# Regrouping and re-pacing the modulation-weight streaming (column groups, load-ahead, background tracks)

A Trainium2 kernel in Tile, reviewed for correctness before it was run.

## The reference

~~~python
import math
import jax, jax.numpy as jnp
from jax import lax
import numpy as np
D_MODEL = 1024
BATCH = 1
SEQ = 128
DEPTH = 2
DEC_BATCH = 1
DEC_SEQ = 256
PAST_LEN = 128
GRID_W = 64
D_FF = 2816
S5_WIDTH = 512
S5_GROUP = 16
S5_GROUPS = S5_WIDTH // S5_GROUP
S5_STATE = 64
CONV_WIDTH = 256
CONV_K = 31
SG_WIDTH = 256
SG_CHUNK = 128
SG_HEADS = 4
SG_HEAD_DIM = SG_WIDTH // SG_HEADS
N_BRANCH = 3
IN_COLS = S5_WIDTH + 2 * CONV_WIDTH + 2 * SG_WIDTH
N_MOD = 9
EPS = 1e-6
kernel_name = 'hybrid_s5_conv_sgmlp_diffusion_step'
def _rmsnorm(x, g):
    xf = x.astype(jnp.float32)
    y = xf * lax.rsqrt(jnp.mean(xf * xf, axis=-1, keepdims=True) + EPS)
    return (y * g.astype(jnp.float32)).astype(x.dtype)
def _layernorm(x, g, b):
    xf = x.astype(jnp.float32)
    mu = jnp.mean(xf, axis=-1, keepdims=True)
    var = jnp.mean(jnp.square(xf - mu), axis=-1, keepdims=True)
    y = (xf - mu) * lax.rsqrt(var + EPS)
    return (y * g.astype(jnp.float32) + b.astype(jnp.float32)).astype(x.dtype)
def _swiglu(h, w1, w2):
    g, u = jnp.split(h @ w1, 2, axis=-1)
    return (jax.nn.silu(g) * u) @ w2
def _cmul(ar, ai, br, bi):
    return ar * br - ai * bi, ar * bi + ai * br
def _ssm_combine(e1, e2):
    a1r, a1i, b1r, b1i = e1
    a2r, a2i, b2r, b2i = e2
    ar, ai = _cmul(a2r, a2i, a1r, a1i)
    br, bi = _cmul(a2r, a2i, b1r, b1i)
    return ar, ai, br + b2r, bi + b2i
def _s5_direction(u, a_re, a_im, log_dt, b_re, b_im, c_re, c_im, h0, reverse):
    f32 = jnp.float32
    a_re = a_re.astype(f32); a_im = a_im.astype(f32)
    b_re = b_re.astype(f32); b_im = b_im.astype(f32)
    c_re = c_re.astype(f32); c_im = c_im.astype(f32)
    dt = jnp.exp(log_dt.astype(f32))[:, None]
    mag = jnp.exp(a_re * dt)
    abar_r, abar_i = mag * jnp.cos(a_im * dt), mag * jnp.sin(a_im * dt)
    den = a_re * a_re + a_im * a_im
    nr, ni = abar_r - 1.0, abar_i
    qr = (nr * a_re + ni * a_im) / den
    qi = (ni * a_re - nr * a_im) / den
    bbar_r = qr[..., None] * b_re - qi[..., None] * b_im
    bbar_i = qr[..., None] * b_im + qi[..., None] * b_re
    bu_r = jnp.einsum('gph,blgh->blgp', bbar_r, u)
    bu_i = jnp.einsum('gph,blgh->blgp', bbar_i, u)
    first = -1 if reverse else 0
    ir, ii = _cmul(abar_r, abar_i, h0[..., 0].astype(f32), h0[..., 1].astype(f32))
    bu_r = bu_r.at[:, first].add(ir)
    bu_i = bu_i.at[:, first].add(ii)
    ar = jnp.broadcast_to(abar_r, bu_r.shape)
    ai = jnp.broadcast_to(abar_i, bu_i.shape)
    _, _, sr, si = lax.associative_scan(_ssm_combine, (ar, ai, bu_r, bu_i), reverse=reverse, axis=1)
    y = jnp.einsum('ghp,blgp->blgh', c_re, sr) - jnp.einsum('ghp,blgp->blgh', c_im, si)
    last = 0 if reverse else -1
    h_final = jnp.stack([sr[:, last], si[:, last]], axis=-1)
    return y, h_final
def _s5_branch(z, P, l, h0):
    bn, L, _ = z.shape
    zf = z.astype(jnp.float32)
    u = zf.reshape(bn, L, S5_GROUPS, S5_GROUP)
    ys, hs = [], []
    for d, rev in ((0, False), (1, True)):
        y, hT = _s5_direction(u, P['s5_a_re'][l, d], P['s5_a_im'][l, d], P['s5_log_dt'][l, d],
                              P['s5_b_re'][l, d], P['s5_b_im'][l, d],
                              P['s5_c_re'][l, d], P['s5_c_im'][l, d], h0[:, d], rev)
        ys.append(y)
        hs.append(hT)
    y = (ys[0] + ys[1]).reshape(bn, L, S5_WIDTH) + P['s5_d'][l].astype(jnp.float32) * zf
    y = jax.nn.gelu(y)
    y = y * jax.nn.sigmoid(y @ P['s5_w_glu'][l].astype(jnp.float32))
    return y.astype(z.dtype), jnp.stack(hs, axis=1)
def _conv_branch(z, P, l):
    a, b = jnp.split(z, 2, axis=-1)
    g = a * jax.nn.sigmoid(b)
    w = P['conv_w'][l].astype(g.dtype)[:, None, :]
    y = lax.conv_general_dilated(g, w, window_strides=(1,), padding=[(CONV_K // 2, CONV_K // 2)],
                                 dimension_numbers=('NWC', 'WIO', 'NWC'),
                                 feature_group_count=CONV_WIDTH)
    y = y + P['conv_b'][l]
    y = _layernorm(y, P['conv_ln_g'][l], P['conv_ln_b'][l])
    return jax.nn.silu(y)
def _sgmlp_branch(z, P, l):
    bn, L, _ = z.shape
    z = jax.nn.gelu(z)
    u, v = jnp.split(z, 2, axis=-1)
    v = _layernorm(v, P['sg_ln_g'][l], P['sg_ln_b'][l])
    v = v.reshape(bn, L // SG_CHUNK, SG_CHUNK, SG_HEADS, SG_HEAD_DIM)
    s = jnp.einsum('hqk,bnkhc->bnqhc', P['sg_w'][l], v) + P['sg_b'][l].T[None, None, :, :, None]
    return u * s.reshape(bn, L, SG_WIDTH)
def _mixer(h, P, l, h0):
    z = h @ P['w_in'][l]
    z_a, z_b, z_c = jnp.split(z, [S5_WIDTH, S5_WIDTH + 2 * CONV_WIDTH], axis=-1)
    y_a, h_final = _s5_branch(z_a, P, l, h0)
    y_b = _conv_branch(z_b, P, l)
    y_c = _sgmlp_branch(z_c, P, l)
    gates = jax.nn.sigmoid(h @ P['w_gate'][l] + P['b_gate'][l])
    g_a, g_b, g_c = jnp.split(gates, N_BRANCH, axis=-1)
    merged = (g_a * (y_a @ P['w_br_a'][l]) + g_b * (y_b @ P['w_br_b'][l])
              + g_c * (y_c @ P['w_br_c'][l]))
    return merged @ P['w_out'][l], h_final
def _layer(x, cond, P, l, h0):
    mod = (jax.nn.silu(cond) @ P['w_mod'][l] + P['b_mod'][l]).reshape(cond.shape[0], N_MOD, 1, D_MODEL)
    sh1, sc1, gt1, sh2, sc2, gt2, sh3, sc3, gt3 = [mod[:, i] for i in range(N_MOD)]
    h = _rmsnorm(x, P['norm_g'][l, 0]) * (1.0 + sc1) + sh1
    x = x + 0.5 * gt1 * _swiglu(h, P['ffn_w1'][l, 0], P['ffn_w2'][l, 0])
    h = _rmsnorm(x, P['norm_g'][l, 1]) * (1.0 + sc2) + sh2
    y, h_final = _mixer(h, P, l, h0)
    x = x + gt2 * y
    h = _rmsnorm(x, P['norm_g'][l, 2]) * (1.0 + sc3) + sh3
    x = x + 0.5 * gt3 * _swiglu(h, P['ffn_w1'][l, 1], P['ffn_w2'][l, 1])
    return x, h_final
def _grid_pos_embed(n_tokens, dim):
    rows = n_tokens // GRID_W
    rr, cc = jnp.meshgrid(jnp.arange(rows, dtype=jnp.float32), jnp.arange(GRID_W, dtype=jnp.float32), indexing='ij')
    quarter = dim // 4
    omega = 1.0 / (10000.0 ** (jnp.arange(quarter, dtype=jnp.float32) / quarter))
    def emb(p):
        ang = p.reshape(-1)[:, None] * omega[None, :]
        return jnp.concatenate([jnp.sin(ang), jnp.cos(ang)], axis=-1)
    return jnp.concatenate([emb(rr), emb(cc)], axis=-1)
def setup_inputs(seed: int = 0) -> dict:
    key = jax.random.key(seed)
    ks = jax.random.split(key, 40)
    f32 = jnp.float32
    def nrm(k, shape, s):
        return jax.random.normal(k, shape, f32) * s
    n_idx = jnp.arange(S5_STATE, dtype=f32)
    s5a = (DEPTH, 2, S5_GROUPS, S5_STATE)
    s5b = (DEPTH, 2, S5_GROUPS, S5_STATE, S5_GROUP)
    s5c = (DEPTH, 2, S5_GROUPS, S5_GROUP, S5_STATE)
    return {
        'x_prompt': nrm(ks[0], (BATCH, SEQ, D_MODEL), 1.0),
        'x_sample': nrm(ks[1], (DEC_BATCH, DEC_SEQ, D_MODEL), 1.0),
        'state_ssm': nrm(ks[2], (DEC_BATCH, DEPTH, 2, S5_GROUPS, S5_STATE, 2), 0.1),
        'c': nrm(ks[3], (DEC_BATCH, D_MODEL), 1.0),
        'c_ctx': nrm(ks[4], (D_MODEL,), 1.0),
        'w_mod': nrm(ks[5], (DEPTH, D_MODEL, N_MOD * D_MODEL), 0.5 * D_MODEL ** -0.5),
        'b_mod': nrm(ks[6], (DEPTH, N_MOD * D_MODEL), 0.02),
        'norm_g': 1.0 + nrm(ks[7], (DEPTH, 3, D_MODEL), 0.02),
        'ffn_w1': nrm(ks[8], (DEPTH, 2, D_MODEL, 2 * D_FF), D_MODEL ** -0.5),
        'ffn_w2': nrm(ks[9], (DEPTH, 2, D_FF, D_MODEL), D_FF ** -0.5),
        'w_in': nrm(ks[10], (DEPTH, D_MODEL, IN_COLS), D_MODEL ** -0.5),
        'w_gate': nrm(ks[11], (DEPTH, D_MODEL, N_BRANCH * D_MODEL), D_MODEL ** -0.5),
        'b_gate': nrm(ks[12], (DEPTH, N_BRANCH * D_MODEL), 0.02),
        's5_a_re': -0.5 + nrm(ks[13], s5a, 0.01),
        's5_a_im': math.pi * n_idx + nrm(ks[14], s5a, 0.01),
        's5_log_dt': jax.random.uniform(ks[15], (DEPTH, 2, S5_GROUPS), f32, math.log(1e-3), math.log(1e-1)),
        's5_b_re': nrm(ks[16], s5b, (2 * S5_GROUP) ** -0.5),
        's5_b_im': nrm(ks[17], s5b, (2 * S5_GROUP) ** -0.5),
        's5_c_re': nrm(ks[18], s5c, S5_STATE ** -0.5),
        's5_c_im': nrm(ks[19], s5c, S5_STATE ** -0.5),
        's5_d': nrm(ks[20], (DEPTH, S5_WIDTH), 1.0),
        's5_w_glu': nrm(ks[21], (DEPTH, S5_WIDTH, S5_WIDTH), S5_WIDTH ** -0.5),
        'w_br_a': nrm(ks[22], (DEPTH, S5_WIDTH, D_MODEL), S5_WIDTH ** -0.5),
        'conv_w': nrm(ks[23], (DEPTH, CONV_K, CONV_WIDTH), CONV_K ** -0.5),
        'conv_b': nrm(ks[24], (DEPTH, CONV_WIDTH), 0.02),
        'conv_ln_g': 1.0 + nrm(ks[25], (DEPTH, CONV_WIDTH), 0.02),
        'conv_ln_b': nrm(ks[26], (DEPTH, CONV_WIDTH), 0.02),
        'w_br_b': nrm(ks[27], (DEPTH, CONV_WIDTH, D_MODEL), CONV_WIDTH ** -0.5),
        'sg_ln_g': 1.0 + nrm(ks[28], (DEPTH, SG_WIDTH), 0.02),
        'sg_ln_b': nrm(ks[29], (DEPTH, SG_WIDTH), 0.02),
        'sg_w': nrm(ks[30], (DEPTH, SG_HEADS, SG_CHUNK, SG_CHUNK), SG_CHUNK ** -0.5),
        'sg_b': 1.0 + nrm(ks[31], (DEPTH, SG_HEADS, SG_CHUNK), 0.02),
        'w_br_c': nrm(ks[32], (DEPTH, SG_WIDTH, D_MODEL), SG_WIDTH ** -0.5),
        'w_out': nrm(ks[33], (DEPTH, D_MODEL, D_MODEL), D_MODEL ** -0.5),
        'final_g': 1.0 + nrm(ks[34], (D_MODEL,), 0.02),
    }
def reference(x_prompt, x_sample, state_ssm, c, c_ctx, w_mod, b_mod, norm_g, ffn_w1, ffn_w2,
              w_in, w_gate, b_gate, s5_a_re, s5_a_im, s5_log_dt, s5_b_re, s5_b_im, s5_c_re, s5_c_im,
              s5_d, s5_w_glu, w_br_a, conv_w, conv_b, conv_ln_g, conv_ln_b, w_br_b,
              sg_ln_g, sg_ln_b, sg_w, sg_b, w_br_c, w_out, final_g):
    P = dict(w_mod=w_mod, b_mod=b_mod, norm_g=norm_g, ffn_w1=ffn_w1, ffn_w2=ffn_w2,
             w_in=w_in, w_gate=w_gate, b_gate=b_gate, s5_a_re=s5_a_re, s5_a_im=s5_a_im,
             s5_log_dt=s5_log_dt, s5_b_re=s5_b_re, s5_b_im=s5_b_im, s5_c_re=s5_c_re, s5_c_im=s5_c_im,
             s5_d=s5_d, s5_w_glu=s5_w_glu, w_br_a=w_br_a, conv_w=conv_w, conv_b=conv_b,
             conv_ln_g=conv_ln_g, conv_ln_b=conv_ln_b, w_br_b=w_br_b, sg_ln_g=sg_ln_g,
             sg_ln_b=sg_ln_b, sg_w=sg_w, sg_b=sg_b, w_br_c=w_br_c, w_out=w_out)
    xc = x_prompt
    h_zero = jnp.zeros((x_prompt.shape[0], 2, S5_GROUPS, S5_STATE, 2), jnp.float32)
    ctx_states = []
    for l in range(DEPTH):
        xc, h_final = _layer(xc, c_ctx[None, :], P, l, h_zero)
        ctx_states.append(h_final)
    y_prompt = _rmsnorm(xc, final_g)
    new_state_ssm = jnp.stack(ctx_states, axis=1)
    xs = x_sample + _grid_pos_embed(x_sample.shape[1], D_MODEL).astype(x_sample.dtype)[None]
    for l in range(DEPTH):
        xs, _ = _layer(xs, c, P, l, state_ssm[:, l])
    y_sample = _rmsnorm(xs, final_g)
    return (y_prompt, y_sample, new_state_ssm)
_first_inputs = setup_inputs
def setup_inputs(seed=0):
    import zlib
    import numpy as np
    out = dict(_first_inputs(seed))
    spreads = {}
    factors = {'state_ssm': 7.45,
     'norm_g': 3.028,
     'b_gate': 8.0,
     's5_a_re': 4.46,
     's5_c_re': 5.996,
     's5_c_im': 6.057,
     'conv_b': 8.0,
     'conv_ln_g': 8.0,
     'conv_ln_b': 8.0,
     'sg_ln_g': 8.0,
     'sg_ln_b': 8.0,
     'sg_b': 8.0,
     'final_g': 2.823}
    for name, (base, spread) in spreads.items():
        noise = np.random.default_rng([zlib.crc32(name.encode()), seed]).standard_normal(out[name].shape)
        drawn = base * np.exp(spread * noise) if base else spread * noise
        out[name] = __import__('jax').numpy.asarray(drawn.astype(out[name].dtype))
    for name, factor in factors.items():
        out[name] = (out[name] * factor).astype(out[name].dtype)
    return out
_narrow_inputs = setup_inputs
def setup_inputs(seed=0):
    out = dict(_narrow_inputs(seed))
    wider = {'s5_a_re': 4.75,
     'conv_ln_g': 9.83,
     'conv_ln_b': 10.3,
     'sg_ln_g': 3.16,
     'sg_ln_b': 3.28,
     'sg_b': 3.29,
     'final_g': 3.14}
    for name, times in wider.items():
        mean = out[name].mean()
        out[name] = (mean + times * (out[name] - mean)).astype(out[name].dtype)
    return out
_drawn_inputs = setup_inputs
def setup_inputs(seed=0):
    import zlib
    import numpy as np
    out = dict(_drawn_inputs(seed))
    spreads = {}
    factors = {}
    for name, (base, spread) in spreads.items():
        noise = np.random.default_rng([zlib.crc32(name.encode()), seed]).standard_normal(out[name].shape)
        drawn = base * np.exp(spread * noise) if base else spread * noise
        out[name] = __import__('jax').numpy.asarray(drawn.astype(out[name].dtype))
    for name, factor in factors.items():
        out[name] = (out[name] * factor).astype(out[name].dtype)
    return out
~~~

## The kernel before

This version passed the check below.

Parts that the change does not touch are left out, as marked.

~~~python
import math
from collections import deque
from functools import partial
from contextlib import ExitStack, nullcontext
import concourse.bass as bass
import concourse.tile as tile
from concourse import mybir
from concourse._compat import with_exitstack
from concourse.masks import make_identity
F32 = mybir.dt.float32
F32R = mybir.dt.float32r
I32 = mybir.dt.int32
AF = mybir.ActivationFunctionType
ALU = mybir.AluOpType
PSUM = bass.MemoryType.PSUM
DRAM = bass.MemoryType.DRAM
P = 128
DEPTH = 2
D = 1024
KD = D // P
NCTX = 128
NLAT = 256
NT = NCTX + NLAT
NX = NT + 2
SEGS = ((0, 0, NCTX), (1, NCTX, NT))
GRID_W = 64
DFF = 2816
FT = DFF // P
CHUNKS = ((0, 8), (8, 16), (16, 22))
NMOD = 9
EPS = 1e-6
G = 32
H = 16
PS = 64
TC = 8
CC = NCTX // TC
CL = NLAT // TC
NCH = CC + CL
EC = CC + 1
EL = CL + 1
NE = EC + EL
CONV_K = 31
PADW = CONV_K // 2
CW = NT + 3 * PADW
CO = CW - 2 * PADW
WU = 1024
MG = 2048
TWO_PI = 2.0 * math.pi
GELU_A = 0.044715
GELU_S = 2.0 * math.sqrt(2.0 / math.pi)
@with_exitstack
def hybrid_step(ctx: ExitStack, tc: tile.TileContext, I, pos_r, pos_c, y_prompt, y_sample, new_state):
    nc = tc.nc
    act, dve, pool, pe = nc.scalar, nc.vector, nc.gpsimd, nc.tensor
    ctx.enter_context(tc.manual_schedule(engines={mybir.EngineType.PE}))
    cst = ctx.enter_context(tc.tile_pool(name="cst", bufs=1))
    wrp = ctx.enter_context(tc.tile_pool(name="wrp", bufs=3))
    whp = ctx.enter_context(tc.tile_pool(name="whp", bufs=3))
    hp = ctx.enter_context(tc.tile_pool(name="hp", bufs=1))
    ap_ = ctx.enter_context(tc.tile_pool(name="ap", bufs=9))
    tp = ctx.enter_context(tc.tile_pool(name="tp", bufs=2))
    mx = ctx.enter_context(tc.tile_pool(name="mx", bufs=1))
    sp = ctx.enter_context(tc.tile_pool(name="sp", bufs=1))
    ps_mm = ctx.enter_context(tc.tile_pool(name="ps_mm", bufs=4, space=PSUM))
    ps_ax = ctx.enter_context(tc.tile_pool(name="ps_ax", bufs=2, space=PSUM))
    ps_tb = ctx.enter_context(tc.tile_pool(name="ps_tb", bufs=2, space=PSUM))
    drm = ctx.enter_context(tc.tile_pool(name="drm", bufs=1, space=DRAM))
    def mm_bank():
        return ps_mm.tile([P, 512], F32, tag="mm", name="mm")
    def ax_bank():
        return ps_ax.tile([P, 512], F32, tag="ax", name="ax")
    def tb_bank():
        return ps_tb.tile([P, 512], F32, tag="tb", name="tb")
    def tmp(name, n=NT):
        if n <= 16:
            return tp.tile([P, n], F32, tag="tiny", name=name, bufs=8)
        return tp.tile([P, n], F32, tag="t", name=name, bufs=8)
    def c4(shape, name):
        return sp.tile(shape, F32, tag="c4", name=name, bufs=5)
    def c3(shape, name):
        return sp.tile(shape, F32, tag="c3", name=name, bufs=5)
    def c2(shape, name):
        return sp.tile(shape, F32, tag="c2", name=name, bufs=7)
    def m6(shape, name, dt=F32):
        return mx.tile(shape, dt, tag="m6", name=name, bufs=4)
    def s1(shape, name):
        return sp.tile(shape, F32, tag="s1", name=name, bufs=7)
    def tt(out, a, b, op, eng=None):
        (eng or dve).tensor_tensor(out, a, b, op=op)
    def mul(out, a, b, eng=None):
        tt(out, a, b, ALU.mult, eng)
    def add(out, a, b, eng=None):
        tt(out, a, b, ALU.add, eng)
    def sub(out, a, b, eng=None):
        tt(out, a, b, ALU.subtract, eng)
    def ts_(out, a, s1, s2=None, op0=ALU.mult, op1=None):
        if s2 is None:
            dve.tensor_scalar(out, a, s1, None, op0=op0)
        else:
            dve.tensor_scalar(out, a, s1, s2, op0=op0, op1=op1)
# ... lines 101 to 105 left out
    ident = cst.tile([P, P], F32, tag="ident", name="ident")
    make_identity(nc, ident)
    ones = cst.tile([P, P], F32, tag="ones", name="ones")
    pool.memset(ones, 1.0)
    eps_t = cst.tile([P, 1], F32, tag="eps", name="eps_t")
    pool.memset(eps_t, EPS)
    def transpose(out, in_, rows):
        pe.transpose(out, in_, ident[:rows, :rows])
    early = {"on": True}
    def ahead():
        return nullcontext() if early["on"] else tc.high_priority()
    def wraw(src, kt, ncol):
        raw = wrp.tile([P, WU], F32, tag="wr", name="wr")
        with ahead():
            nc.sync.dma_start(
                raw[:, : kt * ncol].rearrange("p (k c) -> p k c", c=ncol),
                src.rearrange("(k p) c -> p k c", p=P),
            )
        return raw
    def emit_unit(src, later=None):
        kt, ncol = src.shape[0] // P, src.shape[1]
        raw = wraw(src, kt, ncol)
        n = kt * ncol
        hi = whp.tile([P, WU], F32R, tag="wh", name="wh")
        lo = whp.tile([P, WU], F32R, tag="wl", name="wl")
        if later is None:
            with (ahead() if early["on"] else tc.high_priority(10)):
                split(raw[:, :n], hi[:, :n], lo[:, :n])
        else:
            act.activation(hi[:, :n], raw[:, :n], AF.Copy)
            for a in (slice(0, ncol), slice(ncol, n)):
                later.append(partial(sub, lo[:, a], raw[:, a], hi[:, a].bitcast(F32)))
        return (
            hi[:, :n].rearrange("p (k c) -> p k c", c=ncol),
            lo[:, :n].rearrange("p (k c) -> p k c", c=ncol),
        )
    LOOK = 2
# ... lines 143 to 145 left out
    def prefetch(i):
        while len(ready) <= min(i, len(seq) - 1):
            ready.append(emit_unit(seq[len(ready)]))
    def next_unit(src):
        i = state["i"]
# ... lines 151 to 153 left out
        u = ready[i]
        ready[i] = None
        return u
    def proj_srcs(srcs):
        n = srcs[0].shape[0] // P
        return [s[k0 * P : k1 * P, :] for k0, k1 in kparts(n) for s in srcs]
    def mm3(out, w, x, k, cols, first, last):
        wh, wl = w
        xh, xl = x
        pe.matmul(out, wh[:, k, cols], xh, start=first, stop=False)
        pe.matmul(out, wh[:, k, cols], xl, start=False, stop=False)
        pe.matmul(out, wl[:, k, cols], xh, start=False, stop=last)
        if small:
            for fn in small.popleft():
# ... lines 168 to 175 left out
    tracks = []
    def track(gen, rate, start=0):
        tracks.append([gen, rate, -start * rate])
    def tick():
# ... lines 180 to 194 left out
    def kparts(n):
        return [(k, min(k + 4, n)) for k in range(0, n, 4)]
    def proj(srcs, xs, nt=NT, kfirst=False, between=None):
        n = srcs[0].shape[0] // P
        out = [(mm_bank(), mm_bank()) for _ in srcs]
        for k0, k1 in kparts(n):
            for s, o in zip(srcs, out):
                u = next_unit(s[k0 * P : k1 * P, :])
                if kfirst:
                    order = [(k, m) for k in range(k0, k1) for m in range(2)]
                else:
                    order = [(k, m) for m in range(2) for k in range(k0, k1)]
                for k, m in order:
                    mm3(o[m][:, :nt], u, xs[k], k - k0, mcols(m), k == 0, k == n - 1)
                    if between and m:
                        between()
                tick()
        return out if len(srcs) > 1 else out[0]
    x = [cst.tile([P, NT], F32, tag=f"x{k}", name=f"x{k}") for k in range(KD)]
    tok = {}
    def load_tokens():
        posr = tmp("posr", 4 * (NLAT // GRID_W)).rearrange("p (k r) -> p k r", k=4)
        posc = tmp("posc", 4 * GRID_W).rearrange("p (k c) -> p k c", k=4)
        raws = []
        for t in range(3):
            raw = c4([P, D], "xraw")
            src = I["x_prompt"][0] if t == 0 else I["x_sample"][0, (t - 1) * P : t * P, :]
            nc.sync.dma_start(raw, src)
            raws.append(raw)
        nc.scalar.dma_start(posr, pos_r)
        nc.scalar.dma_start(posc, pos_c)
        tok["x"] = raws, posr, posc
    def tokens(k):
        raws, posr, posc = tok["x"]
        b = mm_bank()
        for t in range(3):
            transpose(b[:, t * P : (t + 1) * P], raws[t][:, k * P : (k + 1) * P], P)
        act.activation(x[k][:, :NCTX], b[:, :NCTX], AF.Copy)
        xv = x[k][:, NCTX:].rearrange("p (r c) -> p r c", c=GRID_W)
        bv = b[:, NCTX:NT].rearrange("p (r c) -> p r c", c=GRID_W)
        nr = NLAT // GRID_W
        if k < 4:
            pv = posr[:, k, :].unsqueeze(2).to_broadcast([P, nr, GRID_W])
        else:
            pv = posc[:, k - 4, :].unsqueeze(1).to_broadcast([P, nr, GRID_W])
        add(xv, bv, pv)
    pv_t = []
    bm_t = []
    def vector_rows(l, q):
        rows = tmp("rows", P)
# ... lines 245 to 263 left out
    def load_vectors(l, rows, rows2):
        b = ax_bank()
        transpose(b[:, :P], rows, P)
        pv = cst.tile([P, P], F32, tag=f"pv{l}", name=f"pv{l}")
        act.activation(pv, b[:, :P], AF.Copy)
        pv_t.append(pv)
        b = ax_bank()
        transpose(b[:, :76], rows2, 76)
        bm = cst.tile([P, 76], F32, tag=f"bm{l}", name=f"bm{l}")
        act.activation(bm, b[:, :76], AF.Copy)
        bm_t.append(bm)
    def svec(l, i):
        return bm_t[l][:, 72 + i : 73 + i]
    silu_c = cst.tile([P, KD, 32], F32, tag="silu_c", name="silu_c")
    def cond_rows():
        pool.memset(silu_c, 0.0)
        crow = tmp("crow", P)[:16, :]
        nc.scalar.dma_start(crow[0:8, :], I["c_ctx"].rearrange("(k p) -> k p", p=P))
        nc.scalar.dma_start(crow[8:16, :], I["c"][0].rearrange("(k p) -> k p", p=P))
        return crow
    def load_cond(crow):
        b = ax_bank()
        transpose(b[:, :16], crow, 16)
        for s in range(2):
            act.activation(silu_c[:, :, s], b[:, 8 * s : 8 * s + 8], AF.Silu)
    mod_t = [cst.tile([P, 72, 2], F32, tag=f"mod{l}", name=f"mod{l}") for l in range(DEPTH)]
    sc_t = [[cst.tile([P, KD, 2], F32, tag=f"sc{l}{i}", name=f"sc{l}{i}") for i in range(3)] for l in range(DEPTH)]
    gt_t = [[cst.tile([P, KD, 2], F32, tag=f"gt{l}{i}", name=f"gt{l}{i}") for i in range(3)] for l in range(DEPTH)]
    def mod_group(l, q):
        half = isinstance(q, tuple)
        if half:
            c0 = q[1] * 512
            starts = [c0, c0 + 256, D + c0, D + c0 + 256]
            parts = [I["w_mod"][l][:, :MG].rearrange("r (a b c) -> r a b c", a=2, b=2)[:, :, q[1], :]]
        else:
            n = min(MG, NMOD * D - q * MG)
            starts = [q * MG + i * n // 4 for i in range(4)]
            parts = [I["w_mod"][l][:, q * MG + c : q * MG + c + WU] for c in range(0, n, WU)]
        w = WU * len(parts) // 4
        nb = w // P
        def load(k):
            raws = []
            for src in parts:
                raw = c4([P, WU], "modw") if half and k > 3 else m6([P, WU], "modw")
                dst = raw.rearrange("p (a c) -> p a c", a=2) if half else raw
                with ahead():
                    nc.sync.dma_start(dst, src[k * P : (k + 1) * P])
                raws.append(raw)
            return raws
        if half:
            loaded = [load(k) for k in range(KD)]
            yield
        b = ax_bank()
        for k in range(KD):
            raws = loaded[k] if half else load(k)
            for s in range(4):
                i, c = divmod(s * w, WU)
                pe.matmul(
                    b[32 * s : 32 * s + 32, :w],
                    silu_c[:, k, :],
                    raws[i][:, c : c + w],
                    start=(k == 0),
                    stop=(k == KD - 1),
                    skip_group_check=True,
                )
            yield
        ev = sp.tile([P, 512], F32, tag="c2", name="modev", bufs=7)
        act.activation(ev[:, :w], b[:, :w], AF.Copy)
        yield
        b2 = ax_bank()
        for j in range(nb):
            transpose(b2[:, j * P : (j + 1) * P], ev[:, j * P : (j + 1) * P], P)
        src = b2[:, :w].rearrange("p (b s r) -> p b s r", s=4, r=32)
        for s, c0 in enumerate(starts):
            j0 = c0 // P
            bias = bm_t[l][:, j0 : j0 + nb].unsqueeze(2).to_broadcast([P, nb, 2])
            add(mod_t[l][:, j0 : j0 + nb, :], src[:, :, s, 0:2], bias)
    pick = cst.tile([P, 2, 32], F32, tag="pick", name="pick")
    pool.memset(pick, 0.0)
    for s_ in range(2):
        pool.memset(pick[:, s_, s_ : s_ + 1], 1.0)
    def mod_wide(l, c0, n=WU):
        acc = [c4([P, WU], f"macc{s}") for s in range(2)]
        for k in range(KD):
            raw = m6([P, WU], "modw")
            nc.sync.dma_start(raw, I["w_mod"][l][k * P : (k + 1) * P, c0 : c0 + WU])
            for s in range(2):
                if k == 0:
                    act.activation(acc[s], raw, AF.Copy, scale=silu_c[:, k, s : s + 1])
                else:
                    stt(acc[s], raw, silu_c[:, k, s : s + 1], acc[s])
                yield
        w = WU // 4
        b = ax_bank()
        for i in range(2):
            for s in range(4):
                pe.matmul(
                    b[32 * s : 32 * s + 32, :w],
                    pick[:, i, :],
                    acc[i][:, s * w : (s + 1) * w],
                    start=(i == 0),
                    stop=(i == 1),
                    skip_group_check=True,
                )
        yield
        mod_out(l, b, [c0 + s * w for s in range(4)], w)
        yield
    def mod_out(l, b, starts, w):
        nb = w // P
        ev = sp.tile([P, 512], F32, tag="c2", name="modev", bufs=7)
        act.activation(ev[:, :w], b[:, :w], AF.Copy)
        b2 = ax_bank()
        for j in range(nb):
            transpose(b2[:, j * P : (j + 1) * P], ev[:, j * P : (j + 1) * P], P)
        src = b2[:, :w].rearrange("p (b s r) -> p b s r", s=4, r=32)
        for s, c0 in enumerate(starts):
            j0 = c0 // P
            bias = bm_t[l][:, j0 : j0 + nb].unsqueeze(2).to_broadcast([P, nb, 2])
            add(mod_t[l][:, j0 : j0 + nb, :], src[:, :, s, 0:2], bias)
    def mod_vec(l, i):
        return mod_t[l][:, 8 * i : 8 * i + 8, :]
    def norm_scale(l, i, k0=0, k1=KD):
        g = pv_t[l][:, 8 * i + k0 : 8 * i + k1].unsqueeze(2).to_broadcast([P, k1 - k0, 2])
        stt(sc_t[l][i][:, k0:k1, :], mod_vec(l, 3 * i + 1)[:, k0:k1, :], 1.0, g, op0=ALU.add, op1=ALU.mult)
    def gate_scale(l, i):
        ts_(gt_t[l][i], mod_vec(l, 3 * i + 2), 1.0 if i == 1 else 0.5)
    def token_sums(b, parts):
        for t, part in enumerate(parts):
            for r in range(0, P, 32):
                pe.matmul(
                    b[r : r + 32, t : t + 1],
                    part[:, r : r + 32],
                    ones[:, 0:1],
                    start=True,
                    stop=True,
                    skip_group_check=True,
                )
    class Stats:
        def __init__(self):
            self.acc = None
            self.std = tmp("std", 4)
            self.loaded = False
        def on(self, m):
            sq = tmp("sq")
# ... lines 408 to 410 left out
            else:
                nacc = tmp("sqacc") if m == 1 else self.acc
                add(nacc, self.acc, sq)
                self.acc = nacc
            if m == 4 and not self.loaded:
                self.preload(sq)
        def preload(self, t):
            act.activation(self.std[:, 3:4], t[:, 0:1], AF.Sqrt, bias=eps_t)
            self.loaded = True
        def finish(self, b):
            token_sums(b, [self.acc[:, t * P : (t + 1) * P] for t in range(3)])
            act.activation(self.std[:, :3], b[:, :3], AF.Sqrt, bias=eps_t, scale=1.0 / D)
            self.rstd = tmp("rstd", 4)
            dve.reciprocal(self.rstd, self.std)
# ... lines 425 to 429 left out
    def bcast_diag(dg):
        b = ax_bank()
        pe.matmul(b[:, :NT], ones, dg, start=True, stop=True)
        return b
    class Lead:
# ... lines 435 to 440 left out
        def raw(self):
            k = len(self.xs)
            hi = ap_.tile([P, NX], F32R, tag="ah", name="xh")
            lo = ap_.tile([P, NX], F32R, tag="al", name="xl")
# ... lines 445 to 453 left out
        def steps(self):
            self.st.finish(ax_bank())
            dg = diag_rows(self.st.rstd)
            yield
# ... lines 458 to 462 left out
            for k in range(KD):
# ... lines 464 to 466 left out
                hi = hp.tile([P, NT], F32R, tag=f"hh{k}", name=f"hh{k}")
                lo = hp.tile([P, NT], F32R, tag=f"hl{k}", name=f"hl{k}")
                mul(t, x[k], rb)
                for s, a, e in SEGS:
# ... lines 471 to 473 left out
                    else:
                        act.activation(t[:, a:e], t[:, a:e], AF.Identity, scale=sc, bias=sh)
                split(t, hi, lo)
                self.hs.append((hi, lo))
            yield
        def start(self):
            track(self.steps(), 1.0)
        def proj(self, src):
            return proj([src], self.xs, NX, True)
        def result(self, b):
            t = tmp("ld")
            s = tmp("lds", 2)
            with tc.high_priority():
                mul(t, b[:, :NT], self.rb)
                act.activation(s, b[:, NT:NX], AF.Copy)
            return t, s
    class First:
# ... lines 491 to 493 left out
        def root(self):
            self.st.finish(ax_bank())
            self.dg = diag_rows(self.st.rstd)
        def bcast(self):
            self.rb = bcast_diag(self.dg)
            self.xr = []
        def scale(self, k0):
            for k in range(k0, k0 + 4):
                t = ap_.tile([P, NX], F32, tag="al", name="xr")[:, :NT]
                mul(t, self.rb[:, :NT], x[k])
                self.xr.append(t)
        def half(self, k0, lows=()):
# ... lines 506 to 509 left out
            for k in range(k0, k0 + 4):
                t = self.xr[k]
                hi = hp.tile([P, NT], F32R, tag=f"hh{k}", name=f"hh{k}")
                lo = hp.tile([P, NT], F32R, tag=f"hl{k}", name=f"hl{k}")
# ... lines 514 to 516 left out
                self.hs.append((hi, lo))
                if k > k0:
                    low(k - 1)
                if k - k0 < len(lows):
                    lows[k - k0]()
            low(k0 + 3)
    def residual(l, i, m, b):
        for s, a, e in SEGS:
            stt(x[m][:, a:e], b[:, a:e], gt_t[l][i][:, m, s : s + 1], x[m][:, a:e])
    def a_pair():
        hi = ap_.tile([P, NX], F32R, tag="ah", name="ah")
        lo = ap_.tile([P, NX], F32R, tag="al", name="al")
        return hi[:, :NT], lo[:, :NT]
    def ffn_srcs(l, j):
        w1 = I["ffn_w1"][l, j]
        w2 = I["ffn_w2"][l, j]
        for c0, c1 in CHUNKS:
            for f in range(c0, c1, 2):
                gu = [w1[:, f * P : (f + 2) * P], w1[:, DFF + f * P : DFF + (f + 2) * P]]
                if f == 0 and (l, j) == (0, 0):
                    yield from proj_srcs(gu)
                else:
                    for s in gu:
                        yield from proj_srcs([s])
            for n in range(4):
                yield from proj_srcs([w2[c0 * P : c1 * P, n * 2 * P : (n + 1) * 2 * P]])
    def ffn(l, j, i, ld, nxt, more=None):
        w1 = I["ffn_w1"][l, j]
        w2 = I["ffn_w2"][l, j]
        lead = 0 if more else 4
        if lead:
            ld.start()
        for ci, (c0, c1) in enumerate(CHUNKS):
            acts = []
            for f in range(c0, c1, 2):
# ... lines 552 to 600 left out
    ms_d = [drm.tile([P, G, 2, P], F32, tag=f"ms{l}", name=f"ms{l}") for l in range(DEPTH)]
    my_d = [drm.tile([P, G, 2, P], F32, tag=f"my{l}", name=f"my{l}") for l in range(DEPTH)]
    k_d = [drm.tile([G, H, 15, H], F32, tag=f"kd{l}", name=f"kd{l}") for l in range(DEPTH)]
    mi_d = [drm.tile([P, G, P], F32, tag=f"mi{l}", name=f"mi{l}") for l in range(DEPTH)]
    rot_d = [drm.tile([P, 4, 2, G // 4, NE], F32, tag=f"rot{l}", name=f"rot{l}") for l in range(DEPTH)]
    rho_d = [drm.tile([P, 4, G // 4, NE], F32, tag=f"rhod{l}", name=f"rhod{l}") for l in range(DEPTH)]
    px_d = [drm.tile([P, 2, 2, TC, G], F32, tag=f"px{l}", name=f"px{l}") for l in range(DEPTH)]
    NG = DEPTH * G
    rho = cst.tile([P, NG], F32, tag="rho", name="rho")
    q_t = cst.tile([P, 2, NG], F32, tag="q_t", name="q_t")
    e8 = cst.tile([P, 2, NG], F32, tag="e8", name="e8")
    LO, HI = slice(0, PS), slice(PS, P)
# ... lines 613 to 638 left out
    MAGIC = 12582912.0
# ... lines 640 to 659 left out
    def s5_params_in(q):
# ... lines 661 to 667 left out
        return raw, ldt
    def s5_params(raw, ldt):
        q = nc.gpsimd
        pool.tensor_copy(raw[:, 2], ldt.unsqueeze(2).to_broadcast([NG, 2, PS]))
# ... lines 672 to 792 left out
    GB = 8
    GS = 4
# ... lines 795 to 929 left out
    def gelu_sig(t, src):
        act.activation(t, src, AF.Square, scale=math.sqrt(GELU_A))
        stt(t, t, 1.0, src, op0=ALU.add, op1=ALU.mult)
        act.activation(t, t, AF.Sigmoid, scale=GELU_S)
    def cols(w, c0):
        return w[:, c0 : c0 + 2 * P]
    def jc(v):
        return v.rearrange("p (j c) -> p j c", j=TC)
    LAST = [
# ... lines 939 to 956 left out
    def mixer(l, ld, nxt):
# ... lines 958 to 966 left out
        zd = drm.tile([G, H, TC, NCH], F32, tag=f"z_d{l}", name="z_d")
        yd = drm.tile([NT, G * H], F32, tag=f"y_d{l}", name="y_d")
# ... lines 969 to 984 left out
        U = m6([P, G, NCH], "U")
# ... lines 986 to 1009 left out
        def to_state(q):
            d = st5[q]
            gs = slice(q * GB, (q + 1) * GB)
            XS = c3([P, 2, GB, NE], "m_xs")
# ... lines 1014 to 1032 left out
            for i in range(2):
                b = tb_bank()
                small.append([partial(product, i, g, b) for g in range(GB)] + [partial(take, i, b)])
        def rotate(q, part):
            d = st5[q]
            cs, sn = fl(d["rot"][:, 0]), fl(d["rot"][:, 1])
# ... lines 1039 to 1184 left out
        us = []
        def sg_u(part):
            if part == 0:
                for m in range(2):
# ... lines 1189 to 1227 left out
        cv = []
        def conv_taps(j0, j1):
            for j in range(j0, j1):
                for m, pad in enumerate(pads):
# ... lines 1232 to 1252 left out
        TOK = (0, NCTX + PADW, NCTX + PADW + P)
# ... lines 1254 to 1263 left out
        def conv_scale():
            cst_["cn"] = []
            for m in range(2):
                cn = tmp("cn")
                for a, c0, n in ((0, 0, NCTX), (NCTX, NCTX + PADW, NLAT)):
                    mul(cn[:, a : a + n], cst_["rb"][:, a : a + n], cv[m][:, c0 : c0 + n])
                act.activation(cn, cn, AF.Identity, scale=pv[:, 54 + m : 55 + m], bias=pv[:, 56 + m : 57 + m])
                s = tmp("cs")
                act.activation(s, cn, AF.Sigmoid)
                cst_["cn"].append((cn, s))
        def conv_out():
            ybt = m6([P, 4, NT], "yb", F32R)
            for m, (cn, s) in enumerate(cst_["cn"]):
                mul(cn, cn, s)
                hl = ybt[:, 2 * m], ybt[:, 2 * m + 1]
                split(cn, *hl)
                ybs.append(hl)
        def side():
            f = lambda fn, *a: (fn, a)
            tap = [f(conv_taps, j, min(j + 3, CONV_K)) for j in range(0, CONV_K, 3)]
            plan = [
                [f(sg_weights)],
# ... lines 1286 to 1330 left out
        state_in()
        track(side(), 1.0)
        bu = ld.proj(cols(w_in, 1024))
        for m in range(2):
            t, sh = ld.result(bu[m])
            for s, a, e in SEGS:
                act.activation(t[:, a:e], t[:, a:e], AF.Identity, bias=sh[:, s : s + 1])
            us.append(t)
        b3 = [mm_bank(), mm_bank(), ax_bank()]
        for k0, k1 in kparts(KD):
            wh, wl = next_unit(cols(w_in, 1280)[k0 * P : k1 * P, :])
            for k in range(k0, k1):
                for t in range(3):
                    c = slice(t * P, (t + 1) * P)
                    hh_, hl_ = hs[k]
                    o = b3[t][:, : 2 * P]
                    pe.matmul(o, hh_[:, c], wh[:, k - k0, :], start=(k == 0), stop=False)
                    pe.matmul(o, hl_[:, c], wh[:, k - k0, :], start=False, stop=False)
                    pe.matmul(o, hh_[:, c], wl[:, k - k0, :], start=False, stop=(k == KD - 1))
            tick()
        v = c3([P, 3, 2 * P], "v")
# ... lines 1352 to 1364 left out
        for m in range(2):
            pad = pads[m]
            c0 = 2 * PADW + NCTX
            mul(pad[:, PADW : PADW + NCTX], ba[m][:, :NCTX], sig[m][:, :NCTX])
            mul(pad[:, c0 : c0 + NLAT], ba[m][:, NCTX:NT], sig[m][:, NCTX:])
        def gate(br, n):
            bs = proj([cols(w_gate, br * D + n * 2 * P)], hs)
            out = []
            for m in range(2):
                i = br * KD + 2 * n + m
                out.append((bs[m][:, :NT], pv[:, 24 + i : 25 + i]))
            return out
        acc = [None] * KD
        for n in range(4):
            gts = []
            for src, bias in gate(2, n):
                gt = tmp("gt")
                with tc.high_priority():
                    act.activation(gt, src, AF.Sigmoid, bias=bias)
                gts.append(gt)
            bs = proj([cols(I["w_br_c"][l], n * 2 * P)], ycs)
            for m in range(2):
                i = 2 * n + m
                acc[i] = ap_.tile([P, NT], F32, tag="ah" if i < 4 else "al", name="acc")
                mul(acc[i], bs[m][:, :NT], gts[m])
        gbs = []
        for n in range(4):
            if n % 2 == 0:
                gbt = m6([P, 4, NT], "gate_b")
            for m, (src, bias) in enumerate(gate(1, n)):
                gt = gbt[:, 2 * (n % 2) + m]
                with tc.high_priority():
                    act.activation(gt, src, AF.Sigmoid, bias=bias)
                gbs.append(gt)
        terms = [2] * KD
        merged = [None] * KD
        def merge(m, bank, g):
            with tc.high_priority():
                mul(g, bank, g)
            add(acc[m], acc[m], g)
            terms[m] -= 1
            if terms[m] == 0:
                hi = hp.tile([P, NT], F32R, tag=f"hh{m}", name=f"hh{m}")
                lo = hp.tile([P, NT], F32R, tag=f"hl{m}", name=f"hl{m}")
# ... lines 1409 to 1412 left out
        for op, n in LAST:
            if op == "gate":
                banks = gate(0, n)
                for bank, bias in banks:
                    gt = tmp("gt")
                    with tc.high_priority():
                        act.activation(gt, bank, AF.Sigmoid, bias=bias)
                    gts.append(gt)
            elif op == "glu":
                bs = proj([cols(I["s5_w_glu"][l], n * 2 * P)], yas)
                for m in range(2):
# ... lines 1424 to 1431 left out
                bs = proj([cols(I["w_br_" + op][l], n * 2 * P)], yfs if op == "a" else ybs)
                for m in range(2):
                    i = 2 * n + m
                    merge(i, bs[m][:, :NT], gts[i] if op == "a" else gbs[i])
        drain()
        first = proj([cols(I["w_out"][l], n * 2 * P) for n in range(2)], merged)
        for n in range(4):
            bs = first[n] if n < 2 else proj([cols(I["w_out"][l], n * 2 * P)], merged)
            for m in range(2):
                residual(l, 1, 2 * n + m, bs[m])
                nxt.st.on(2 * n + m)
                nxt.raw()
    def mod_all(l, qs, after):
        for q in qs:
            yield from mod_group(l, q)
            after(l, q)
    def mod_wides(l, qs, after):
        for q in qs:
            for c0 in range(q * MG, min((q + 1) * MG, NMOD * D), WU):
                yield from mod_wide(l, c0)
            after(l, q)
    def after_mod(l, q):
        if isinstance(q, tuple):
            norm_scale(l, 0, 4 * q[1], 4 * q[1] + 4)
        elif q == 0:
            norm_scale(l, 0)
        elif q == 1:
            gate_scale(l, 0)
        elif q == 2:
            norm_scale(l, 1)
            gate_scale(l, 1)
        elif q == 3:
            norm_scale(l, 2)
        else:
            gate_scale(l, 2)
    def tables(l):
        if l == 0:
            yield from s5_params(*s5_params_in(nc.gpsimd))
        yield from s5_tables(l)
    for l in range(DEPTH):
        seq += list(ffn_srcs(l, 0)) + list(mixer_srcs(l)) + list(ffn_srcs(l, 1))
    class Final:
        def __init__(self):
            self.st = Stats()
            self.xo = []
        def raw(self):
            k = len(self.xo)
            t = hp.tile([P, NT], F32, tag=f"hh{k}", name=f"xo{k}")
            ts_(t, x[k], pv_t[0][:, 120 + k : 121 + k])
            self.xo.append(t)
        def turn(self, ks, banks):
            for t, b in enumerate(banks):
                for k in ks:
                    transpose(b[:, (k % 4) * P : (k % 4 + 1) * P], self.xo[k][:, t * P : (t + 1) * P], P)
        def steps(self):
            yield
            self.lo = [ax_bank(), ax_bank(), tb_bank()]
            self.turn(range(4), self.lo)
            yield
# ... lines 1491 to 1494 left out
        def out(self):
            self.st.finish(mm_bank())
            self.turn((6, 7), self.hi)
            for t in range(3):
                o = wrp.tile([P, D], F32, tag="wr", name=f"yo{t}")
                r = self.st.rstd[:, t : t + 1]
                ts_(o[:, :512], self.lo[t], r)
                act.activation(o[:, 512:], self.hi[t], AF.Copy, scale=r)
                dst = y_prompt[0] if t == 0 else y_sample[0, (t - 1) * P : t * P, :]
                (nc.sync if t != 1 else nc.scalar).dma_start(dst, o)
    crow = cond_rows()
    load_tokens()
    rows0 = vector_rows(0, nc.gpsimd)
    ld = First()
    mods = mod_all(0, [(0, 0)], after_mod)
    with tc.manual_schedule(engines={mybir.EngineType.Activation, mybir.EngineType.DVE, mybir.EngineType.SP}):
        load_cond(crow)
        ld.st.preload(ones)
        for k in range(KD):
            tokens(k)
            if k:
                ld.st.on(k - 1)
        ld.st.on(KD - 1)
        for k in range(5):
            next(mods)
        ld.root()
        next(mods)
        load_vectors(0, *rows0)
        next(mods)
        ld.bcast()
        ld.scale(0)
        for _ in mods:
            pass
        lows = []
        ready.append(emit_unit(seq[0], lows))
        ld.half(0, lows)
        prefetch(1)
        rest = mod_all(0, [(0, 1)], after_mod)
        next(rest)
        ld.scale(4)
    def second_half():
        yield from rest
        ld.half(4)
        yield
    def settled():
        yield
        early["on"] = False
        yield
    def other_vectors():
        rows1 = vector_rows(1, nc.sync)
        yield
        load_vectors(1, *rows1)
        yield
    second = second_half()
    parts = deque((0, 0, 1, 2, 1, 2, 3, 1))
    def more():
        for _ in range(parts.popleft() if parts else 0):
            next(second)
    track(settled(), 1.0, 2)
    track(other_vectors(), 0.25, 8)
    for l in range(DEPTH):
        if l == 0:
            track(mod_all(0, [1], after_mod), 0.6)
            track(mod_all(0, [2, 3], after_mod), 0.4, 20)
            track(tables(0), 1.9, 8)
        else:
            track(tables(1), 1.6, 8)
            track(mod_all(1, [3, 4], after_mod), 0.5, 10)
        nxt = Lead(l, 1)
        ffn(l, 0, 0, ld, nxt, None if l else more)
        ld, nxt = nxt, Lead(l, 2)
        mixer(l, ld, nxt)
        if l == 0:
            track(mod_all(0, [4], after_mod), 1.0)
            track(mod_all(1, [0], after_mod), 0.4, 14)
            track(mod_wides(1, [1, 2], after_mod), 1.2, 4)
        ld, nxt = nxt, Lead(l + 1, 0) if l + 1 < DEPTH else Final()
        ffn(l, 1, 2, ld, nxt)
        ld = nxt
    ld.out()
_INS = [
    "x_prompt", "x_sample", "state_ssm", "c", "c_ctx", "w_mod", "b_mod", "norm_g", "ffn_w1", "ffn_w2",
    "w_in", "w_gate", "b_gate", "s5_a_re", "s5_a_im", "s5_log_dt", "s5_b_re", "s5_b_im", "s5_c_re", "s5_c_im",
    "s5_d", "s5_w_glu", "w_br_a", "conv_w", "conv_b", "conv_ln_g", "conv_ln_b", "w_br_b",
    "sg_ln_g", "sg_ln_b", "sg_w", "sg_b", "w_br_c", "w_out", "final_g",
]
_OUTS = [
    ((1, NCTX, D), "float32"),
# ... lines 1583 to 1585 left out
def _positions():
# ... lines 1587 to 1591 left out
    def emb(n):
        ang = np.arange(n, dtype=np.float32)[:, None] * omega[None, :]
        e = np.concatenate([np.sin(ang), np.cos(ang)], axis=-1).astype(np.float32)
        return np.ascontiguousarray(e.T.reshape(4, P, n).transpose(1, 0, 2))
    return emb(NLAT // GRID_W), emb(GRID_W)
def kernel(**inputs):
    import numpy as _np
    import concourse.bacc as _bacc
    import concourse.tile as _tile
    from concourse import mybir as _mybir
    from concourse.bass_utils import run_bass_kernel_spmd as _run
    nc = _bacc.Bacc("TRN2", target_bir_lowering=False, num_devices=1)
    arrays, ins, pos, args = {}, {}, [], []
    for name in _INS:
        a = _np.ascontiguousarray(inputs[name])
        arrays[f"in_{name}_dram"] = a
        ins[name] = nc.dram_tensor(
            f"in_{name}_dram", a.shape, _mybir.dt.from_np(a.dtype), kind="ExternalInput"
        ).ap()
    for name, a in zip(("pos_r", "pos_c"), _positions()):
        arrays[f"in_{name}_dram"] = a
        pos.append(nc.dram_tensor(f"in_{name}_dram", a.shape, F32, kind="ExternalInput").ap())
    for i, (shape, dtype) in enumerate(_OUTS):
        dt = _mybir.dt.from_np(_np.dtype(dtype))
        args.append(nc.dram_tensor(f"out_{i}_dram", shape, dt, kind="ExternalOutput").ap())
    with _tile.TileContext(nc) as tc:
        hybrid_step(tc, ins, *pos, *args)
    r = _run(nc, [arrays], core_ids=[0])
    return tuple(r.results[0][f"out_{i}_dram"] for i in range(len(_OUTS)))
~~~

## The change

The modulation projection is rewritten so that `w_mod` streams in 1536-column groups, which fill a whole `m6` slot, with two k-rows handled per step. The next step's loads are issued before the current step's products. `mod_half` keeps the split start-up, `mod_cols` replaces `mod_group` for the rest, and `mod_done` derives the scale and gate updates from the columns just completed. The background tracks are merged and given new rates so that the DMA traffic spreads evenly over each FFN.

~~~diff
--- before.py
+++ after.py
@@ -43,9 +43,9 @@
 PADW = CONV_K // 2
 CW = NT + 3 * PADW
 CO = CW - 2 * PADW
 WU = 1024
-MG = 2048
+MG = 1536
 TWO_PI = 2.0 * math.pi
 GELU_A = 0.044715
 GELU_S = 2.0 * math.sqrt(2.0 / math.pi)
 @with_exitstack
@@ -288,57 +288,66 @@
             act.activation(silu_c[:, :, s], b[:, 8 * s : 8 * s + 8], AF.Silu)
     mod_t = [cst.tile([P, 72, 2], F32, tag=f"mod{l}", name=f"mod{l}") for l in range(DEPTH)]
     sc_t = [[cst.tile([P, KD, 2], F32, tag=f"sc{l}{i}", name=f"sc{l}{i}") for i in range(3)] for l in range(DEPTH)]
     gt_t = [[cst.tile([P, KD, 2], F32, tag=f"gt{l}{i}", name=f"gt{l}{i}") for i in range(3)] for l in range(DEPTH)]
-    def mod_group(l, q):
-        half = isinstance(q, tuple)
-        if half:
-            c0 = q[1] * 512
-            starts = [c0, c0 + 256, D + c0, D + c0 + 256]
-            parts = [I["w_mod"][l][:, :MG].rearrange("r (a b c) -> r a b c", a=2, b=2)[:, :, q[1], :]]
-        else:
-            n = min(MG, NMOD * D - q * MG)
-            starts = [q * MG + i * n // 4 for i in range(4)]
-            parts = [I["w_mod"][l][:, q * MG + c : q * MG + c + WU] for c in range(0, n, WU)]
-        w = WU * len(parts) // 4
-        nb = w // P
+    def band_products(b, k, raw, w):
+        for s in range(4):
+            pe.matmul(
+                b[32 * s : 32 * s + 32, :w],
+                silu_c[:, k, :],
+                raw[:, s * w : s * w + w],
+                start=(k == 0),
+                stop=(k == KD - 1),
+                skip_group_check=True,
+            )
+    def mod_half(l, half):
+        c0 = half * 512
+        part = I["w_mod"][l][:, : 2 * D].rearrange("r (a b c) -> r a b c", a=2, b=2)[:, :, half, :]
         def load(k):
+            raw = c4([P, WU], "modw") if k > 3 else m6([P, WU], "modw")
+            with ahead():
+                nc.sync.dma_start(raw.rearrange("p (a c) -> p a c", a=2), part[k * P : (k + 1) * P])
+            return raw
+        loaded = [load(k) for k in range(KD)]
+        yield
+        b = ax_bank()
+        for k in range(KD):
+            band_products(b, k, loaded[k], 256)
+            yield
+        yield from mod_out(l, b, [c0, c0 + 256, D + c0, D + c0 + 256], 256)
+        norm_scale(l, 0, 4 * half, 4 * half + 4)
+    def mod_cols(l, c0, c1, early_loads=True):
+        steps = [(c, min(MG, c1 - c), k) for c in range(c0, c1, MG) for k in range(0, KD, 2)]
+        def load(c, n, k0):
             raws = []
-            for src in parts:
-                raw = c4([P, WU], "modw") if half and k > 3 else m6([P, WU], "modw")
-                dst = raw.rearrange("p (a c) -> p a c", a=2) if half else raw
+            for k in (k0, k0 + 1):
+                raw = m6([P, n], "modw")
                 with ahead():
-                    nc.sync.dma_start(dst, src[k * P : (k + 1) * P])
+                    nc.sync.dma_start(raw, I["w_mod"][l][k * P : (k + 1) * P, c : c + n])
                 raws.append(raw)
             return raws
-        if half:
-            loaded = [load(k) for k in range(KD)]
+        nxt = load(*steps[0]) if early_loads else None
+        yield
+        for i, (c, n, k0) in enumerate(steps):
+            raws = nxt if early_loads else load(c, n, k0)
+            if early_loads and i + 1 < len(steps):
+                nxt = load(*steps[i + 1])
             yield
-        b = ax_bank()
-        for k in range(KD):
-            raws = loaded[k] if half else load(k)
-            for s in range(4):
-                i, c = divmod(s * w, WU)
-                pe.matmul(
-                    b[32 * s : 32 * s + 32, :w],
-                    silu_c[:, k, :],
-                    raws[i][:, c : c + w],
-                    start=(k == 0),
-                    stop=(k == KD - 1),
-                    skip_group_check=True,
-                )
+            if k0 == 0:
+                b = ax_bank()
+            for j in range(2):
+                band_products(b, k0 + j, raws[j], n // 4)
             yield
-        ev = sp.tile([P, 512], F32, tag="c2", name="modev", bufs=7)
-        act.activation(ev[:, :w], b[:, :w], AF.Copy)
-        yield
-        b2 = ax_bank()
-        for j in range(nb):
-            transpose(b2[:, j * P : (j + 1) * P], ev[:, j * P : (j + 1) * P], P)
-        src = b2[:, :w].rearrange("p (b s r) -> p b s r", s=4, r=32)
-        for s, c0 in enumerate(starts):
-            j0 = c0 // P
-            bias = bm_t[l][:, j0 : j0 + nb].unsqueeze(2).to_broadcast([P, nb, 2])
-            add(mod_t[l][:, j0 : j0 + nb, :], src[:, :, s, 0:2], bias)
+            if k0 == KD - 2:
+                yield from mod_out(l, b, [c + s * (n // 4) for s in range(4)], n // 4)
+                mod_done(l, c, n)
+    def mod_done(l, c0, n):
+        for i in range(NMOD):
+            if c0 < (i + 1) * D <= c0 + n:
+                if i % 3 == 1:
+                    norm_scale(l, i // 3)
+                elif i % 3 == 2:
+                    gate_scale(l, i // 3)
     pick = cst.tile([P, 2, 32], F32, tag="pick", name="pick")
     pool.memset(pick, 0.0)
     for s_ in range(2):
         pool.memset(pick[:, s_, s_ : s_ + 1], 1.0)
@@ -365,14 +374,16 @@
                     stop=(i == 1),
                     skip_group_check=True,
                 )
         yield
-        mod_out(l, b, [c0 + s * w for s in range(4)], w)
+        yield from mod_out(l, b, [c0 + s * w for s in range(4)], w)
+        mod_done(l, c0, n)
         yield
     def mod_out(l, b, starts, w):
         nb = w // P
         ev = sp.tile([P, 512], F32, tag="c2", name="modev", bufs=7)
         act.activation(ev[:, :w], b[:, :w], AF.Copy)
+        yield
         b2 = ax_bank()
         for j in range(nb):
             transpose(b2[:, j * P : (j + 1) * P], ev[:, j * P : (j + 1) * P], P)
         src = b2[:, :w].rearrange("p (b s r) -> p b s r", s=4, r=32)
@@ -1440,31 +1451,11 @@
             for m in range(2):
                 residual(l, 1, 2 * n + m, bs[m])
                 nxt.st.on(2 * n + m)
                 nxt.raw()
-    def mod_all(l, qs, after):
-        for q in qs:
-            yield from mod_group(l, q)
-            after(l, q)
-    def mod_wides(l, qs, after):
-        for q in qs:
-            for c0 in range(q * MG, min((q + 1) * MG, NMOD * D), WU):
-                yield from mod_wide(l, c0)
-            after(l, q)
-    def after_mod(l, q):
-        if isinstance(q, tuple):
-            norm_scale(l, 0, 4 * q[1], 4 * q[1] + 4)
-        elif q == 0:
-            norm_scale(l, 0)
-        elif q == 1:
-            gate_scale(l, 0)
-        elif q == 2:
-            norm_scale(l, 1)
-            gate_scale(l, 1)
-        elif q == 3:
-            norm_scale(l, 2)
-        else:
-            gate_scale(l, 2)
+    def mod_wides(l, c0, c1):
+        for c in range(c0, c1, WU):
+            yield from mod_wide(l, c)
     def tables(l):
         if l == 0:
             yield from s5_params(*s5_params_in(nc.gpsimd))
         yield from s5_tables(l)
@@ -1505,9 +1496,9 @@
     crow = cond_rows()
     load_tokens()
     rows0 = vector_rows(0, nc.gpsimd)
     ld = First()
-    mods = mod_all(0, [(0, 0)], after_mod)
+    mods = mod_half(0, 0)
     with tc.manual_schedule(engines={mybir.EngineType.Activation, mybir.EngineType.DVE, mybir.EngineType.SP}):
         load_cond(crow)
         ld.st.preload(ones)
         for k in range(KD):
@@ -1528,9 +1519,9 @@
         lows = []
         ready.append(emit_unit(seq[0], lows))
         ld.half(0, lows)
         prefetch(1)
-        rest = mod_all(0, [(0, 1)], after_mod)
+        rest = mod_half(0, 1)
         next(rest)
         ld.scale(4)
     def second_half():
         yield from rest
@@ -1553,22 +1544,21 @@
     track(settled(), 1.0, 2)
     track(other_vectors(), 0.25, 8)
     for l in range(DEPTH):
         if l == 0:
-            track(mod_all(0, [1], after_mod), 0.6)
-            track(mod_all(0, [2, 3], after_mod), 0.4, 20)
+            track(mod_cols(0, 2 * D, 8 * D), 0.66, 4)
             track(tables(0), 1.9, 8)
         else:
             track(tables(1), 1.6, 8)
-            track(mod_all(1, [3, 4], after_mod), 0.5, 10)
+            track(mod_cols(1, 6 * D, NMOD * D), 0.36, 10)
         nxt = Lead(l, 1)
         ffn(l, 0, 0, ld, nxt, None if l else more)
         ld, nxt = nxt, Lead(l, 2)
         mixer(l, ld, nxt)
         if l == 0:
-            track(mod_all(0, [4], after_mod), 1.0)
-            track(mod_all(1, [0], after_mod), 0.4, 14)
-            track(mod_wides(1, [1, 2], after_mod), 1.2, 4)
+            track(mod_cols(0, 8 * D, NMOD * D, False), 1.0)
+            track(mod_cols(1, 0, 2 * D, False), 0.5, 14)
+            track(mod_wides(1, 2 * D, 6 * D), 1.2, 4)
         ld, nxt = nxt, Lead(l + 1, 0) if l + 1 < DEPTH else Final()
         ffn(l, 1, 2, ld, nxt)
         ld = nxt
     ld.out()
~~~

## The check

The check is the build for the chip, then a run in the instruction-level simulator with its race detector on. The run must end, and the outputs must be finite and agree with the reference within bounds. The ways it can end:

A. it passes
B. a data race: two accesses to the same memory (SBUF, PSUM or DRAM) that nothing orders, a PSUM bank conflict among them
C. a semaphore race: a wait that different increments can meet, or an increment or clear that is not ordered with a wait and can change what the wait sees
D. deadlock or hang: instructions wait on each other for ever, whether the build finds the cycle, the simulator stops, or the run times out
E. NaN or inf turns up in an output or on the way
F. wrong values: finite, but they differ from the reference by more than the check allows
G. a read of memory that was never written or still holds another tile's data, or an access out of bounds
H. the build refuses the kernel: no space, an operand or instruction that the hardware rules do not allow, or a check of the builder such as low-precision accumulation
I. the chip stops the program with an error

## The review, before the run

**Order of production and use (greatest risk).** The tracks are Python generators advanced by `tick()`, so the tick at which a producer is emitted decides whether Tile sees a dependency. A consumer emitted before its producer gets none.

`gt_t[0][0]` is written only by `gate_scale(0, 0)`. It is read by `residual(0, 0, m, b)`.

- Old: `mod_all(0, [1], after_mod)` at rate 0.6, start 0. It took 8 k-steps, one step for `ev` and one for the output, so 10 nexts and tick 17.
- New: `track(mod_cols(0, 2 * D, 8 * D), 0.66, 4)`. There is one opening load yield, four load/product pairs (8), one `ev` yield, and then the output plus `mod_done`. That is 11 nexts, and 4 + 11/0.66 = 20.7, so tick 21.

The consumer's time follows from `ffn_srcs`. Chunk 0 has four f-pairs, each with two sources of two k-parts, so 16 units. The first down projection is units 17 and 18, and `proj` ticks once per unit. If each chunk's down banks go straight into `residual`, m = 0, 1 are read after tick 18 and m = 2, 3 after tick 20.

At tick 18 the new track has credit 0.66·14 = 9.24. The products for k = 6, 7 are emitted, but neither `ev` nor the gate is. The gate tile would then be read before its only write. Counting the first next from credit zero moves the gate only to tick 20, which is still too late for m = 0, 1.

The FFN's down section is left out, so direct use per chunk is inferred. Three things support it:
- No accumulator for eight output tiles is visible.
- `residual` takes a bank.
- The old gate track ended at tick 17, just ahead of 18. Likewise `8 * D` still runs at rate 1.0 and ends at tick 11.

**Other deadlines, found safe.**
- `norm_scale(0,1)` comes at next 20, tick 35, before the first `nxt.raw()` near tick 66.
- `gate_scale(0,1)` comes at tick 48 and `norm_scale(0,2)` at tick 62, of 68.
- `norm_scale(1,0)` comes at 14 + 20/0.5 = 54, before 66.
- `mod_cols(1, 6 * D, …)` ends at 10 + 20/0.36, tick 66.
- The four wides now take 19 nexts each, 76 in all, and at rate 1.2 after a delay of 4 that comes to tick 68.
- `mod_done` hits every boundary: 3D lies in 2048..3584, 5D in 3584..5120, 6D in 5120..6656 and 8D in 6656..8192.

**`m6` slots.** `U`, `yb` and `gate_b` already need 32·48 = 4·384 = 1536 floats, so the slot does not grow. Load-ahead holds 2 + 2 = 4 tiles, exactly `bufs=4`. The four tiles of `mod_half(0, 1)` are consumed within the first two units, before the new track's first load at tick 6. Both load-ahead tracks end before `U`. In the second FFN `early_loads=False` leaves 2 tiles plus 1 for the wide. A hidden `m6` user in `s5_tables` could deadlock against the in-order PE, but none is visible.

**PSUM.** Bands are 384 wide at most, below 512 fp32. The four bands sit in separate quadrants, so their starts do not clear each other, as the Trainium skill's page "PSUM — Partial Sum Buffer" describes. `b` is copied to `ev` before `b2` is requested, so two `ax` slots suffice here.

**Layout.** Widths of 384, 256 and 128 give `nb` = 3, 2, 1. All `starts` are multiples of 128, and the `(b s r)` view still matches the transposed bands.

**Start-up.** `mod_half` keeps the yield count: eight products, `ev`, then output. The ten nexts in `parts` still reach `ld.half(4)`.

**Numerics.** The products and their k order per column are unchanged.

**Least trusted place:** `track(mod_cols(0, 2 * D, 8 * D), 0.66, 4)` against chunk 0's residual. A never-written `cst` tile would show as a refused read.

A 0.27, B 0.02, C 0.01, D 0.14, E 0.16, F 0.03, G 0.34, H 0.02, I 0.01

Forecast: G

## The result

The version read memory that it had not written, or went out of bounds.

~~~text
RuntimeError: Attempt to read data for sbuf tensor gt00_118 (id: 26) accessed memory that's uninitialized
~~~

## The repair

A later version passed the same check. Against the failing version:

~~~diff
--- before.py
+++ after.py
@@ -1539,19 +1539,19 @@
     second = second_half()
     parts = deque((0, 0, 1, 2, 1, 2, 3, 1))
     def more():
         for _ in range(parts.popleft() if parts else 0):
             next(second)
     track(settled(), 1.0, 2)
     track(other_vectors(), 0.25, 8)
     for l in range(DEPTH):
         if l == 0:
-            track(mod_cols(0, 2 * D, 8 * D), 0.66, 4)
+            track(mod_cols(0, 2 * D, 8 * D), 0.7)
             track(tables(0), 1.9, 8)
         else:
             track(tables(1), 1.6, 8)
             track(mod_cols(1, 6 * D, NMOD * D), 0.36, 10)
         nxt = Lead(l, 1)
         ffn(l, 0, 0, ld, nxt, None if l else more)
         ld, nxt = nxt, Lead(l, 2)
         mixer(l, ld, nxt)
         if l == 0:
~~~

## Why

The message names `gt00_118`. The name comes from `name=f"gt{l}{i}"`, so the tile is `gt_t[0][0]`, the feed-forward gate of layer 0. In the code shown its only writer is `gate_scale(0, 0)`. The only reader shown is `residual(0, 0, m, b)`, through `gt_t[l][i][:, m, s : s + 1]`.

The fault is in the pacing of that writer: `track(mod_cols(0, 2 * D, 8 * D), 0.66, 4)`. A track is a generator advanced by `tick()`. Tile sees the write only when the generator reaches it, and a read traced earlier gets no dependency on a later write.

Nexts needed to reach `gate_scale(0, 0)` in the new `mod_cols`:
- 1: the opening load.
- 2 to 9: four steps with two yields each, load then products.
- 10: the `ev` copy in `mod_out`.
- 11: the transposes, the adds, and `mod_done(0, 2048, 1536)`, where `2048 < 3072 <= 3584` calls the gate.

`track` starts the credit at `-start * rate`, so 11 nexts at 0.66 after a delay of 4 take 4 + 16.7 = 20.7, tick 21.

The reader comes earlier. Chunk 0 has four f-pairs of four units each, 16 ticks. The first down projection takes ticks 17 and 18, and `residual` for m = 0, 1 follows tick 18. At tick 18 the credit is 9.24, so neither `ev` nor the gate has been emitted. The read is traced before the write, and the simulator stops on it.

The old code needed 10 nexts at 0.6 with no delay, tick 17. It was one tick ahead of the reader.

The repair changes one line, to `track(mod_cols(0, 2 * D, 8 * D), 0.7)`. The gate now lands at 11/0.7 = 15.7, tick 16, so the write is traced before the read and Tile orders the two. This is a cure of the order, not a silenced check, although the deadline still rests on counted ticks and nothing enforces it.

Dropping the delay of 4 is the part that matters. By the same count, 0.66 without a delay gives tick 17, which is enough, while 0.7 with the delay gives tick 20, which is too late (both not run). The higher rate only adds margin.

The repair touches nothing else. `mod_half`, `band_products`, the load-ahead, the later tracks and `mod_done`'s boundaries stand unchanged in the version that passed. The extra next uses up the old margin: by the same count, at the old rate of 0.6 with no delay, 11 nexts end at tick 19, also too late, though counting the first next from credit zero would give tick 17 (not run).

The evidence does not settle three things. The message does not name the reading instruction. The bodies of `tick()` and of the down projections in `ffn` are left out, so the exact tick may shift by one or two. The reader at chunk 0 is inferred from the count and fits both the message and the one-line repair.

## On a chip

Yes, it would do harm. The program itself places the first reads of `gt_t[0][0]` before its only write shown, so `residual` would scale those parts of the feed-forward output by whatever bytes SBUF held and corrupt `x`, and nothing shown would raise an error. This rests on the code; nothing shown says what those bytes would be.

## The review in hindsight

The review forecast G and was right. The step that decided it was counting both sides in ticks: "4 + 11/0.66 = 20.7, so tick 21" for the writer, against m = 0, 1 read "after tick 18". It also tried the other reading of the credit rule and found tick 20, still late.

It marked as inferred that each chunk's banks go straight into `residual`, and gave reasons, among them that the old gate track ended at tick 17, just ahead of the reader.

One wording is loose. The last paragraph speaks of "A never-written `cst` tile", but the tile is written, only after its first reads. That fits its own count better, and the outcome was the refused read. Of the other deadlines it listed as safe, those on other tracks use lines the repair leaves alone, and those on the repaired track come earlier. That track's first load moves up too, by the same count from tick 6 to tick 2, so the review's `m6` sentence about tick 6 does not carry over to the repaired version, which passed.

## What to carry to other kernels

When work is emitted by generators paced against a main loop, the emission order decides whether the framework makes a read wait for its write. After any change to yields, group sizes, rates or start offsets, recount the nexts up to each write and compare the resulting tick with the tick of the first read. A delayed start costs its full length at the first deadline, and a small rise in rate may not win it back.
